# A change to a kernel

A Trainium2 kernel in raw Bass. Each change is traced through the code before it is run; then its result is given, and at the end why.

## The inputs

From the reference program:

~~~python
D_MODEL = 2048
BATCH = 1
SEQ = 512
DEPTH = 1
N_MIXERS = 2
NSA_HEADS = 16
NSA_GROUPS = 4
NSA_HEAD_DIM = 128
NSA_REP = NSA_HEADS // NSA_GROUPS
CMP_LEN = 32
CMP_STRIDE = 16
SEL_BLOCK = 64
N_SELECT = 16
WINDOW = 512
Q_BLOCK = 128
NSA_IN = NSA_HEADS * NSA_HEAD_DIM + 6 * NSA_GROUPS * NSA_HEAD_DIM + 3 * NSA_HEADS
ML_HEADS = 8
ML_V_DIM = D_MODEL // ML_HEADS
ML_QK_DIM = ML_V_DIM // 2
ML_CHUNK = 64
ML_IN = 2 * ML_HEADS * ML_QK_DIM + 2 * ML_HEADS * ML_V_DIM + 2 * ML_HEADS
D_FF = -(-8 * D_MODEL // (3 * 256)) * 256
EPS = 1e-6
NEG_INIT = -1e30
kernel_name = 'hybrid_nsa_mlstm_swiglu_trunk'
_drawn_inputs = setup_inputs
def setup_inputs(seed: int = 0) -> dict:
    key = jax.random.key(seed)
    ks = jax.random.split(key, 24)
    n_nsa = sum(1 for i in range(DEPTH) if i % N_MIXERS == 0)
    n_ml = sum(1 for i in range(DEPTH) if i % N_MIXERS == 1)
    dh = NSA_HEAD_DIM
    f32 = jnp.float32
    def nrm(k, shape, scale):
        return jax.random.normal(k, shape, f32) * scale
    f_bias = jnp.linspace(3.0, 6.0, ML_HEADS, dtype=f32)
    b_if = jnp.concatenate([nrm(ks[14], (n_ml, ML_HEADS), 0.1),
                            f_bias[None, :] + nrm(ks[15], (n_ml, ML_HEADS), 0.1)], axis=-1)
    return {
        'x': nrm(ks[0], (BATCH, SEQ, D_MODEL), 1.0),
        'norm_mix_g': 1.0 + nrm(ks[1], (DEPTH, D_MODEL), 0.02),
        'norm_ffn_g': 1.0 + nrm(ks[2], (DEPTH, D_MODEL), 0.02),
        'nsa_w_in': nrm(ks[3], (n_nsa, D_MODEL, NSA_IN), D_MODEL ** -0.5),
        'nsa_b_gate': nrm(ks[4], (n_nsa, 3 * NSA_HEADS), 0.1),
        'nsa_q_norm_g': 1.0 + nrm(ks[5], (n_nsa, dh), 0.02),
        'nsa_k_norm_g': 1.0 + nrm(ks[6], (n_nsa, 3, dh), 0.02),
        'nsa_cmp_pos': nrm(ks[7], (n_nsa, 2, CMP_LEN, dh), 0.1),
        'nsa_cmp_w1': nrm(ks[8], (n_nsa, 2, CMP_LEN * dh, dh), (CMP_LEN * dh) ** -0.5),
        'nsa_cmp_b1': nrm(ks[9], (n_nsa, 2, dh), 0.02),
        'nsa_cmp_w2': nrm(ks[10], (n_nsa, 2, dh, dh), dh ** -0.5),
        'nsa_w_out': nrm(ks[11], (n_nsa, NSA_HEADS * dh, D_MODEL), (NSA_HEADS * dh) ** -0.5),
        'ml_w_in': nrm(ks[12], (n_ml, D_MODEL, ML_IN), D_MODEL ** -0.5),
        'ml_b_if': b_if,
        'ml_out_norm_g': 1.0 + nrm(ks[13], (n_ml, ML_HEADS * ML_V_DIM), 0.02),
        'ml_w_out': nrm(ks[16], (n_ml, ML_HEADS * ML_V_DIM, D_MODEL), (ML_HEADS * ML_V_DIM) ** -0.5),
        'ffn_w_gate': nrm(ks[17], (DEPTH, D_MODEL, D_FF), D_MODEL ** -0.5),
        'ffn_w_up': nrm(ks[18], (DEPTH, D_MODEL, D_FF), D_MODEL ** -0.5),
        'ffn_w_down': nrm(ks[19], (DEPTH, D_FF, D_MODEL), D_FF ** -0.5),
    }
def setup_inputs(seed=0):
    import zlib
    import numpy as np
    out = dict(_drawn_inputs(seed))
    spreads = {}
    factors = {'norm_mix_g': 8.0,
     'norm_ffn_g': 3.832,
     'nsa_b_gate': 7.011,
     'nsa_q_norm_g': 8.0,
     'nsa_k_norm_g': 8.0,
     'nsa_cmp_b1': 8.0}
    for name, (base, spread) in spreads.items():
        noise = np.random.default_rng([zlib.crc32(name.encode()), seed]).standard_normal(out[name].shape)
        drawn = base * np.exp(spread * noise) if base else spread * noise
        out[name] = __import__('jax').numpy.asarray(drawn.astype(out[name].dtype))
    for name, factor in factors.items():
        out[name] = (out[name] * factor).astype(out[name].dtype)
    return out
~~~

## The kernel

This version passes the check below. Parts that the changes do not touch are left out, as marked.

~~~python
import concourse.bass as bass
from concourse import mybir
from contextlib import ExitStack
P = 128
S, D = 512, 2048
HEADS, GROUPS, DH = 16, 4, 128
REP = HEADS // GROUPS
CMP_LEN, CMP_STRIDE = 32, 16
N_CMP = (S - CMP_LEN) // CMP_STRIDE + 1
CPAD = 32
SEL_BLOCK, N_SELECT, WINDOW = 64, 16, 512
D_FF = 5632
# ... lines 13 to 55 left out
def nsa_swiglu_block(nc, x, mix_g, ffn_g, w_in, b_gate, q_g, k_g, cmp_pos, cmp_w1, cmp_b1, cmp_w2,
# ... lines 57 to 61 left out
    with ctx:
# ... lines 63 to 66 left out
        def sem(name):
            return ctx.enter_context(nc.semaphore(name))
# ... lines 69 to 75 left out
        qh, ql = sb("qh", [P, REP, S], f32r), sb("ql", [P, REP, S], f32r)
# ... lines 77 to 96 left out
        hdn3 = over("hdn3", [P, GROUPS, 3, CPAD], pt_at + 1536)
        rows = over("rows", [P, P], pt_at + 3072)
        sq = sb("sq", [P, 2, S])
        diag = sq[:, :, :].rearrange("p a s -> p (a s)").rearrange("p (j c) -> p j c", c=P)
        rbc = over("rbc", [P, S], nc.sbuf_base - 4 * S)
        ident = sb("ident", [P, P])
        inv128 = sb("inv128", [P, P])
        neg_half = sb("neg_half", [P, 1])
        causal = sb("causal", [P, S], bf16)
        causal_cmp = sb("causal_cmp", [P, TT, CPAD], bf16)
        cols = sb("cols", [P, 72])
        gains = sb("gains", [P, 3])
        bgate = sb("bgate", [P, NG])
        gates = sb("gates", [P, TT, NG])
        gates_g = sb("gates_g", [P, TT, 3 * REP])
        hb = sb("hb", [P, 2])
        kch, kcl = sb("kch", [P, GROUPS, CPAD], f32r), sb("kcl", [P, GROUPS, CPAD], f32r)
        kcg = sb("kcg", [P, 2, CPAD], f32r)
        pc3 = sb("pc3", [P, TT, 3, CPAD])
        vc, vcg = sb("vc", [3 * CPAD, GROUPS, DH], f32r), sb("vcg", [3 * CPAD, DH], f32r)
        pc = sb("pc", [P, REP * TT, CPAD])
        ptc = sb("ptc", [3 * CPAD, S], f32r)
        rqs, rqn, nrq = (sb(n, [P, REP * TT]) for n in ("rqs", "rqn", "nrq"))
        krr = sb("krr", [P, 8])
        ss, rr = sb("ss", [P, 16]), sb("rr", [P, 4])
        cmx, csum = sb("cmx", [P, REP * TT]), sb("csum", [P, REP * TT])
        nb, sums, wgt = (sb(n, [P, 2]) for n in ("nb", "sums", "wgt"))
        ps = ctx.enter_context(nc.psum_tensor("ps", [P, 8, S], f32))
        def bank(b):
            return ps[:, b, :]
        rows_loaded, gain_loaded, gain2_loaded = sem("rows_loaded"), sem("gain_loaded"), sem("gain2_loaded")
        w2_loaded, bgate_loaded = sem("w2_loaded"), sem("bgate_loaded")
        x_loaded = [sem(f"x_loaded{t}") for t in range(TT)]
        x2_loaded = sem("x2_loaded")
        raw_loaded = [sem(f"raw_loaded{i}") for i in range(RAW)]
        hi_ready, lo_ready, units_used = sem("hi_ready"), sem("lo_ready"), sem("units_used")
        zeroed, consts_ready = sem("zeroed"), sem("consts_ready")
        vector_done = sem("vector_done")
        ones_ready, gain_banks, gain_ready = sem("ones_ready"), sem("gain_banks"), sem("gain_ready")
        ss_done, rms_den, rms_root, h_ready = sem("ss_done"), sem("rms_den"), sem("rms_root"), sem("h_ready")
        hT_banks, hT_hi, hT_lo = sem("hT_banks"), sem("hT_hi"), sem("hT_lo")
        rowsT_done, cols_ready, pos_hi, pos_lo = sem("rowsT_done"), sem("cols_ready"), sem("pos_hi"), sem("pos_lo")
        gateT_copied, gates_done = sem("gateT_copied"), sem("gates_done")
        gate_arg, gate_exp, gates_ready = sem("gate_arg"), sem("gate_exp"), sem("gates_ready")
        c_hi, c_lo, hb_ready, gelu_done = sem("c_hi"), sem("c_lo"), sem("hb_ready"), sem("gelu_done")
        kc_done, kc_sq, kc_raw, kcsum_done, kc_den = (sem(n) for n in ("kc_done", "kc_sq", "kc_raw", "kcsum_done", "kc_den"))
        kc_root, kc_diag, kcb_done, kc_norm = sem("kc_root"), sem("kc_diag"), sem("kcb_done"), sem("kc_norm")
        kc_hi, kc_lo, vc_done, vc_hi, vc_ready = (sem(n) for n in ("kc_hi", "kc_lo", "vc_done", "vc_hi", "vc_ready"))
        vst_ready, ksq_ready, kst_ready, ksum_done = sem("vst_ready"), sem("ksq_ready"), sem("kst_ready"), sem("ksum_done")
        first_halves = sem("first_halves")
# ... lines 147 to 153 stand in the diff
        ot_hi, ot_lo, own_hi, own_lo = sem("ot_hi"), sem("ot_lo"), sem("own_hi"), sem("own_lo")
        x2_staged, x2a_added, x2b_added, x2_sq = sem("x2_staged"), sem("x2a_added"), sem("x2b_added"), sem("x2_sq")
        h2_ready, h2T_banks, h2T_hi, h2T_lo = sem("h2_ready"), sem("h2T_banks"), sem("h2T_hi"), sem("h2T_lo")
        r2_den, r2_root, r2_diag, rb_done = sem("r2_den"), sem("r2_root"), sem("r2_diag"), sem("rb_done")
        gs_ready, silu_done, m_ready, m_hi, m_lo = (sem(n) for n in ("gs_ready", "silu_done", "m_ready", "m_hi", "m_lo"))
        tile_done, m_tile = sem("tile_done"), sem("m_tile")
        down_loaded = [sem(f"down_loaded{i}") for i in range(4)]
        t3_loaded, t3_summed, t1_summed = sem("t3_loaded"), sem("t3_summed"), sem("t1_summed")
        sums_ready, m_sums = sem("sums_ready"), sem("m_sums")
        y_added, stored = sem("y_added"), sem("stored")
        w_in_v = w_in[0].rearrange("(q k p) c -> q p k c", k=4, p=P)
        w_in_8 = w_in[0].rearrange("(q k p) c -> q p k c", k=8, p=P)
        w_gate_v = w_gate[0].rearrange("(q k p) c -> q p k c", k=4, p=P)
        w_up_v = w_up[0].rearrange("(q k p) c -> q p k c", k=4, p=P)
        w1_v = cmp_w1[0].rearrange("t (j l p) c -> t j p l c", l=8, p=P)
        w_out_v = w_out[0].rearrange("(q k p) c -> q p k c", k=4, p=P)
        w_down_v = w_down[0].rearrange("(s b c p) n -> c p s b n", b=2, c=2, p=P)
        def wait(eng, s, base, per=0, i=0):
            eng.wait_ge(s, i * per + base if per else base)
        def late(fill, j):
            return ended(w for w in fill[j] if w % 8 != 7) + (ended(w for w in fill[j - 1] if w % 8 == 7) if j else [])
        def part_halves(fill, j):
            return [(w // 8, w % 2) for w in fill[j] if w % 8 >= 6]
        def ended(halves):
            return [w // 2 for w in halves if w % 2]
        class Own:
            def __init__(self, eng):
                self.eng, self.base, self.local, self.per, self.i = eng, 0, 0, 0, 0
            def done(self, ins):
                ins.then_inc(vector_done, 1)
                self.local += 1
            def settle(self):
                wait(self.eng, vector_done, self.base + self.local, self.per, self.i)
            def enter(self, i, per):
                self.base += self.local
                self.local, self.per, self.i = 0, per, i
            def leave(self, turns):
                assert self.local == self.per, (self.local, self.per)
                self.base += turns * self.per
                self.local, self.per, self.i = 0, 0, 0
        H_BANKS = [0, 1, 2, 3, 4, 5, 6, 7, 2, 3, 4, 5, 6, 7, 2, 3]
        def proj_bank(p, part):
            return 2 if isinstance(p, int) and p == 0 and part % 2 == 0 else 6
        def pt_tiles(i, pt):
            t, bk = i % TT, bank(4 + i % 2)
            if t < TT - 1:
                return [(pt[:, t:t + 3 * t + 1:3, :], bk[:, 0:(t + 1) * P].rearrange("p (k c) -> p k c", c=P))]
            return [(pt[:, t:t + 7:3, :], bk[:, 0:t * P].rearrange("p (k c) -> p k c", c=P)),
                    (pt[:, PT_AT[t] + t, :], bk[:, t * P:(t + 1) * P])]
        def down_bank(j):
# ... lines 204 to 210 left out
        def _(sp):
# ... lines 212 to 222 left out
            def group_units(first, per, g, g1):
                for b, (ca, cb) in enumerate(((KVCOL[3], KVCOL[5]), (KVCOL[2], KVCOL[4]))):
                    for q in range(4):
                        n = first + 4 * b + q
                        unit(n, column_halves(n, w_in_v[q][:, :, bass.ds(g1 * DH + ca, DH)],
                                              w_in_v[q][:, :, bass.ds(g1 * DH + cb, DH)]), per, g)
                for b in range(2):
                    for q in range(4):
                        n = first + 8 + 4 * b + q
                        unit(n, k_halves(n, w_in_v[q][:, :, bass.ds(g1 * (REP * DH) + (QCOL + b * 256), 256)], 4),
# ... lines 233 to 259 left out
            def up_unit(n, s, i, j):
                b, q, w = j // 8, j % 8 // 2, (w_gate_v, w_up_v)[j % 2]
                src = w[q][:, :, bass.ds(i * 1024 + s * 512 + b * 256, 256)]
                for dst, half in k_halves(n, src, 4):
                    sp.dma_start(dst, half).then_inc(raw_loaded[n % RAW], 16)
            def down_block(r, s, i, quad):
                dst, done = (t3[:, :], t3_loaded) if r == W12_COPY else (down[:, r, :], down_loaded[r])
                r = 1 if r == W12_COPY else r
                c, col = r // 2, quad * 1024 + r % 2 * 512
                for b in range(2):
                    src = w_down_v[c][:, bass.ds(i * 2 + s, 1), b, col:col + 512].rearrange("p s n -> p (s n)")
                    sp.dma_start(dst[:, b * 512:(b + 1) * 512], src).then_inc(done, 16)
# ... lines 272 to 297 left out
            for quad in range(2):
                for done, row, half in ((2, 0, 0), (5, 2, 1), (6, 0, 1), (7, 2, 0)):
                    at = (slice(None), slice(row, row + 2), slice(quad * 1024 + half * 512, quad * 1024 + half * 512 + 512))
                    sp.wait_ge(y_added, (SLABS - 1) * DOWN + quad * QUAD + done)
# ... lines 302 to 304 left out
        def _(pool):
# ... lines 306 to 315 left out
            pool.memset(kch[:, :, :].bitcast(f32), 0.0).then_inc(zeroed, 1)
            pool.memset(kcl[:, :, :].bitcast(f32), 0.0).then_inc(zeroed, 1)
# ... lines 318 to 328 left out
            def inverse_root(ap, done):
                n, m = ap.shape
                pool.tensor_tensor(ap, ap, neg_half[0:n, 0:1].to_broadcast([n, m]), ALU.pow).then_inc(done, 1)
# ... lines 332 to 361 left out
        def _(act):
# ... lines 363 to 394 left out
            for ty in range(2):
                for j in range(CMP_UNITS):
# ... lines 397 to 409 left out
                    if n == CMP_UNITS + 7:
                        act.wait_ge(kc_norm, 1)
                        copy(kch[:, :, 0:N_CMP], sq[:, 0, 0:NC4].rearrange("p (c g) -> p g c", g=GROUPS))\
# ... lines 413 to 472 left out
            def attention(g, fill, tail, last):
                def compressed_exp():
                    wait(act, cs_ready, 1, 1, g)
                    nc.scalar.activation(pc[:, :, :], pc[:, :, :], ACT.Exp).then_inc(c_exp, 1)
# ... lines 477 to 485 left out
                        wait(act, pv_done, i // TT, 2 * REP, g)
                    for dst, src in pt_tiles(i, pth):
                        last = copy(dst, src)
                    last.then_inc(pt_hi, 1)
                def head_out(h):
                    wait(act, pv_done, 2 * (h + 1), 2 * REP, g)
                    if last:
                        copy(hTh[:, OWN + h, :], bank(1)).then_inc(own_hi, 1)
                    else:
                        copy(ot[:, bass.ds(g * REP + h, 1), :].rearrange("p a b -> p (a b)"), bank(1))\
                            .then_inc(o_ready, 1)
                def first_out(q):
                    copy(hTh[:, 2 * q:2 * q + 2, :], ot[:, 2 * q:2 * q + 2, :]).then_inc(ot_hi, 1)
                def after(j):
                    return ended(fill[j]) if last else late(fill, j)
                def stage(u, half):
                    c = u // 3
                    act.wait_ge(units_used, A0 + u + 1)
                    if half == 0 and c == 0:
                        act.wait_ge(k_lo, GROUPS)
                    elif half == 0 and c == 1:
                        act.wait_ge(v_lo, GROUPS)
                    elif half == 0:
                        act.wait_ge(x2a_added, 2 * c - 2)
                    copy((vst if c % 2 else kst)[:, half, :], bank(6 + half)).then_inc(x2_staged, 1)
                def splits(units):
                    for u in units:
                        if last and u % 3 == 2:
                            stage(u, 0)
                            stage(u, 1)
                        if last:
                            split(A0 + u + RING)
                        else:
                            split(P0 + P_UNITS + u + RING, P_UNITS, g)
                if last:
                    act.wait_ge(o_ready, OWN)
                    first_out(0)
                    first_out(1)
                probs(0)
                compressed_exp()
                if last:
                    for q in range(2, OWN // 2):
                        first_out(q)
                for i in range(1, STEPS + 1):
                    if i < STEPS:
                        probs(i)
                    if i == 1:
                        splits(ended(HEAD_FILL))
                    j = i - 1
                    if j % 8 == 0 and j < STEPS:
# ... lines 536 to 547 stand in the diff
                            keys_split(g + 1)
                if not last:
                    part_out(P_UNITS, g + 1, g + 1, 3, 1)
                head_out(REP - 1)
                splits(ended(tail + [END_A] if last else tail))
                if not last:
                    values_split(g + 1)
            for g in range(LAST):
                attention(g, FILL_P, TAIL_P, False)
            attention(LAST, FILL_A, TAIL_A, True)
            def hidden_part(c):
                for kk in range(4):
                    act.wait_ge(h2T_banks, 4 * c + kk + 1)
                    copy(hTh[:, 4 * c + kk, :], bank(kk + 4 * (c == 3))).then_inc(h2T_hi, 1)
            for c in range(4):
                split(B0 + 2 * c + RING)
                if c:
                    hidden_part(c - 1)
                split(B0 + 2 * c + 1 + RING)
                for t in range(TT):
                    act.wait_ge(x2b_added, 4 * c + 4)
                    if c or t:
                        act.wait_ge(x2_sq, 4 * c + t)
                    nc.scalar.activation(pbuf[:, 0, :], x2[:, t, c * 512:(c + 1) * 512], ACT.Square,
                                         accum_out=ss[:, 4 * c + t:4 * c + t + 1]).then_inc(x2_sq, 1)
            def up_split(n, s, i, j):
                r = F0 + s * G_UNITS + j
                wait(act, raw_loaded[r % RAW], 32 * (r // RAW + 1), 64 * G_UNITS // RAW, i)
                wait(act, units_used, n - RING + 1, 2 * TURN, i)
                copy(wh[:, n % RING, :], raw[:, r % RAW, :]).then_inc(hi_ready, 1)
            def down_split(n, s, i, j):
                turn, o = 2 * (s - 1) + j // QUAD, j % QUAD
                if o in (0, 1, 5):
                    r = (0, 2, 0, 0, 0, 3)[o]
                    wait(act, down_loaded[r], 32 * (turn + 1), 128, i)
                    src = down[:, r, :]
                elif o in (3, 4):
                    src, done = ((down[:, 1, :], t1_summed), (t3[:, :], t3_summed))[o - 3]
                    wait(act, done, 16 * (turn + 1), 64, i)
                else:
                    src, done = (down[:, 0, :], T2_DONE) if o == 2 else (down[:, 2, :], T4_DONE)
                    wait(act, sums_ready, 2 * turn + done, 8, i)
                wait(act, units_used, n - RING + 1, 2 * TURN, i)
                copy(wh[:, n % RING, :], src).then_inc(hi_ready, 1)
            def slab(order, after, n0, s, i):
                ahead = [(s, e) for e in order] + [(s + 1, e) for e in after]
                for p, (kind, j) in enumerate(order):
                    if s == 0 and j == 1:
                        hidden_part(3)
                    if kind == "g" and j in (6, 14):
# ... lines 598 to 623 left out
        def _(dve):
            own = Own(dve)
            def lo(dst, src, hi, done):
                nc.vector.tensor_tensor(dst, src, hi.bitcast(f32), ALU.subtract).then_inc(done, 1)
# ... lines 628 to 661 left out
            for ty in range(2):
                for j in range(CMP_UNITS):
                    n = ty * CMP_UNITS + j
                    if n == 4:
# ... lines 666 to 668 left out
                        own.done(nc.vector.tensor_scalar(gains[:, :], cols[:, 67:70], cols[:, 66:67], None, ALU.mult))
# ... lines 670 to 701 left out
                    if n == CMP_UNITS + 8:
                        dve.wait_ge(kc_hi, 1)
                        lo(kcl[:, :, 0:N_CMP], sq[:, 0, 0:NC4].rearrange("p (c g) -> p g c", g=GROUPS),
                           kch[:, :, 0:N_CMP], kc_lo)
                    if j == CMP_UNITS - 1:
                        dve.wait_ge(units_used, n + 1)
                        own.done(nc.vector.tensor_tensor(hb[:, ty:ty + 1], bank(4)[:, 0:1], cols[:, 64 + ty:65 + ty],
# ... lines 709 to 729 left out
            def queries_out(p, h0, half):
                wait(dve, qsq_ready, h0 + half + 1, 4, p)
                lo(ql[:, h0 + half, :], bank(proj_bank(p, 2 + h0 // 2) + half), qh[:, h0 + half, :], q_lo)
            def part_out(p, part, half):
                if part == 1:
                    keys_out(p, half)
                if part > 1:
                    queries_out(p, 2 * part - 4, half)
            def queries_den(p, h0):
                wait(dve, qsum_done, h0 // 2 + 1, 2, p)
                at = slice(h0 * TT, (h0 + 2) * TT)
                nc.vector.tensor_scalar(rqn[:, at], bank(0 if h0 == 0 else 5)[:, at], EPS, float(DH), ALU.add, ALU.mult)\
                    .then_inc(q_den, 1)
            def keys_split(p):
                wait(dve, k_hi, 1, 1, p)
                lo(kl[:, :, :], kst[:, :, :], kh[:, :, :], k_lo)
            def values_split(p):
                wait(dve, v_hi, 1, 1, p)
                lo(vl[:, :, :].rearrange("p t c -> p (t c)"), vst[:, :, :].rearrange("p a s -> p (a s)"),
                   vh[:, :, :].rearrange("p t c -> p (t c)"), v_lo)
            for u in range(P_UNITS):
                if u % 4 == 3:
                    for half in range(2):
                        part_out(0, u // 4, half)
                if u == 8:
                    keys_den(0)
                if u == 9:
                    keys_diag(0)
                if u == 10:
                    keys_norm(0, 0)
                    keys_norm(0, 1)
                if u == 13:
                    queries_den(0, 0)
                split(P0 + u + RING)
                if u == 1:
                    dve.wait_ge(vc_hi, 1)
                    at = vc[CPAD:2 * CPAD, :, :].rearrange("p g d -> p (g d)")
                    lo(at, bank(5)[CPAD:2 * CPAD, :], at, vc_ready)
                if u == 2:
                    dve.wait_ge(gates_done, 1)
                    dve.wait_ge(bgate_loaded, 16)
                    nc.vector.tensor_tensor(gates[:, :, :], bank(4).rearrange("p (t c) -> p t c", t=TT)[:, :, P - NG:P],
                                            bgate[:, :].rearrange("p (a c) -> p a c", a=1).to_broadcast([P, TT, NG]),
                                            ALU.add).then_inc(gate_arg, 1)
                if u == 3:
                    dve.wait_ge(gate_exp, 1)
                    own.done(nc.vector.tensor_scalar_add(gates[:, :, :], gates[:, :, :], 1.0))
                    own.settle()
                    nc.vector.reciprocal(gates[:, :, :], gates[:, :, :]).then_inc(gates_ready, 1)
                if u == 12:
                    keys_split(0)
# ... lines 781 to 791 stand in the diff
                queries_den(g, 2)
                values_split(g)
                def first_out(q):
                    dve.wait_ge(ot_hi, q + 1)
                    lo(hTl[:, 2 * q:2 * q + 2, :], ot[:, 2 * q:2 * q + 2, :], hTh[:, 2 * q:2 * q + 2, :], ot_lo)
                def after(j):
                    return ended(fill[j]) if last else late(fill, j)
                def splits(units):
                    for u in units:
                        if last and u % 3 == 2:
                            if u == 2:
                                dve.wait_ge(x2_loaded, 16 * TT)
                            c = u // 3
                            for b in range(2):
                                dve.wait_ge(x2_staged, 2 * c + b + 1)
                                at, src = x2[:, 2 * b:2 * b + 2, c * 256:(c + 1) * 256], (vst if c % 2 else kst)[:, b, :]
                                nc.vector.tensor_tensor(at, at, src.rearrange("p (t c) -> p t c", t=2), ALU.add)\
                                    .then_inc(x2a_added, 1)
                        if last:
                            split(A0 + u + RING)
                        else:
                            split(P0 + P_UNITS + u + RING, P_UNITS, g)
                if last:
                    first_out(0)
                    first_out(1)
                wait(dve, rqn_ready, 2, 2, g)
                own.done(nc.vector.tensor_scalar(nrq[:, :], rqn[:, :], -1.0, None, ALU.mult))
                own.settle()
                wait(dve, s_done, 1, STEPS, g)
                own.done(nc.vector.tensor_copy(rqs[:, :], rqn[:, :]))
                def each(ap):
                    return ap.rearrange("p (i a) -> p i a", a=1).to_broadcast([P, REP * TT, CPAD])
                def compressed_scores():
                    sc = ps[:, 0:2, :].rearrange("p b (i n c) -> p (b i) n c", n=2, c=CPAD)
                    wait(dve, cs_done, 1, 1, g)
                    for h in range(REP):
                        at = slice(h * TT, (h + 1) * TT)
                        last_ = nc.vector.tensor_tensor(pc[:, at, :], sc[:, at, 1, :], causal_cmp[:, :, :], ALU.add)
                    own.done(last_)
                    own.settle()
                    own.done(nc.vector.tensor_tensor(pc[:, :, :], pc[:, :, :], sc[:, :, 0, :], ALU.add))
                    own.settle()
                    own.done(nc.vector.reduce_max(cmx[:, :], pc[:, :, :], axis=AX.X))
                    own.settle()
                    own.done(nc.vector.tensor_scalar_max(cmx[:, :], cmx[:, :], FLOOR))
                    own.settle()
                    own.done(nc.vector.tensor_tensor(pc[:, :, :], pc[:, :, :], each(cmx[:, :]), ALU.subtract))
                    own.settle()
                    nc.vector.tensor_tensor(pc[:, :, :], pc[:, :, :], each(rqs[:, :]), ALU.mult).then_inc(cs_ready, 1)
                def compressed_thrice(h):
# ... lines 842 to 844 left out
                    nc.vector.tensor_tensor(
                        pc3[:, :, :, :], pc[:, at, :].rearrange("p t (a c) -> p t a c", a=1).to_broadcast([P, TT, 3, CPAD]),
                        csum[:, at].rearrange("p (t a b) -> p t a b", a=1, b=1).to_broadcast([P, TT, 3, CPAD]),
                        ALU.mult).then_inc(pc_ready, 1)
                def compressed_weigh():
                    wait(dve, c_exp, 1, 1, g)
                    own.done(nc.vector.reduce_sum(csum[:, :], pc[:, :, :], axis=AX.X))
                    own.settle()
                    own.done(nc.vector.tensor_scalar_max(csum[:, :], csum[:, :], 1e-30))
                    own.settle()
                    own.done(nc.vector.reciprocal(csum[:, :], csum[:, :]))
                    own.settle()
                    gate3 = gates_g[:, :, :].rearrange("p t (h b) -> p h t b", b=3)
                    own.done(nc.vector.tensor_tensor(csum[:, :].rearrange("p (h t) -> p h t", h=REP),
# ... lines 859 to 867 left out
                def weigh(i):
                    h, b, t = i // (2 * TT), i // TT % 2, i % TT
                    nk, e = (t + 1) * P, slice(i % 2, i % 2 + 1)
                    wait(dve, exp_done, i + 1, STEPS, g)
                    own.done(nc.vector.tensor_scalar_max(wgt[:, e], sums[:, e], 1e-30))
                    own.settle()
                    own.done(nc.vector.reciprocal(wgt[:, e], wgt[:, e]))
                    own.settle()
                    gate = gates_g[:, t, 3 * h + 1 + b:3 * h + 2 + b]
                    if i == 0:
                        wait(dve, s_done, 2, STEPS, g)
                    nc.vector.tensor_scalar(pbuf[:, i % 2, 0:nk], pbuf[:, i % 2, 0:nk], wgt[:, e], gate, ALU.mult, ALU.mult)\
                        .then_inc(p_ready, 1)
                def pt_part(i):
                    wait(dve, pt_hi, i + 1, STEPS, g)
                    if i + 2 < STEPS:
                        wait(dve, s_done, i + 3, STEPS, g)
                    for (dst, src), (hi, _) in zip(pt_tiles(i, ptl), pt_tiles(i, pth)):
                        last_ = nc.vector.tensor_tensor(dst, src, hi.bitcast(f32), ALU.subtract)
                    last_.then_inc(pt_lo, 1)
                maximum(0)
                compressed_scores()
                if last:
                    for q in range(2, OWN // 2):
                        first_out(q)
                for i in range(1, STEPS + 2):
                    if i <= STEPS:
                        weigh(i - 1)
                    if i % 8 == 2:
                        wait(dve, ptc_hi, i // 8 + 1, REP, g)
                        at = ptc[2 * CPAD:, :]
                        lo(at, bank(0)[2 * CPAD:3 * CPAD, :], at, ptc_ready)
                    if i >= 2:
                        pt_part(i - 2)
                    if i < STEPS:
                        maximum(i)
                    if i == 1:
                        compressed_weigh()
                        splits(ended(HEAD_FILL))
                    if i % 8 == 7 and i < STEPS - 1:
                        compressed_thrice(i // 8 + 1)
                    if i < 2:
                        continue
                    j = i - 2
                    if last and j >= 8 and j % 8 == 0:
                        dve.wait_ge(own_hi, j // 8)
                        lo(hTl[:, OWN + j // 8 - 1, :], bank(1), hTh[:, OWN + j // 8 - 1, :], own_lo)
                    if not last:
                        for part, half in part_halves(fill, j):
                            part_out(g + 1, part, half)
# ... lines 918 to 923 stand in the diff
                        keys_diag(g + 1)
                    if j == KB_AT - 1:
                        keys_norm(g + 1, 0)
                    if j == KB2_AT - 1:
                        keys_norm(g + 1, 1)
                    if j == QSUM_AT - 1:
                        queries_den(g + 1, 0)
                    if j == KSPLIT_AT:
                        keys_split(g + 1)
                if last:
                    dve.wait_ge(own_hi, REP)
                    lo(hTl[:, OWN + REP - 1, :], bank(1), hTh[:, OWN + REP - 1, :], own_lo)
                else:
                    part_out(g + 1, 3, 1)
                splits(ended(tail + [END_A] if last else tail))
            for g in range(LAST):
                attention(g, FILL_P, TAIL_P, False)
            attention(LAST, FILL_A, TAIL_A, True)
            def hidden_part(c):
                for kk in range(4):
                    dve.wait_ge(h2T_hi, 4 * c + kk + 1)
                    lo(hTl[:, 4 * c + kk, :], bank(kk + 4 * (c == 3)), hTh[:, 4 * c + kk, :], h2T_lo)
            for c in range(4):
                for half in range(2):
                    u = 2 * c + half
                    dve.wait_ge(units_used, B0 + u + 1)
                    for b in range(2):
                        at = x2[:, 2 * b:2 * b + 2, u * 256:(u + 1) * 256]
                        nc.vector.tensor_tensor(at, at, bank(4 + 2 * half + b).rearrange("p (t c) -> p t c", t=2),
                                                ALU.add).then_inc(x2b_added, 1)
                    if half == 0:
                        split(B0 + u + RING)
                        if c:
                            hidden_part(c - 1)
                if c == 0:
                    dve.wait_ge(gain2_loaded, 16)
                if c >= 2:
                    dve.wait_ge(h2T_banks, 4 * (c - 1))
                dve.wait_ge(x2b_added, 4 * c + 4)
                nc.vector.tensor_tensor(h_rows[:, c % 2, :, :], x2[:, :, c * 512:(c + 1) * 512],
                                        gain_row[:, c * 512:(c + 1) * 512].rearrange("p (a d) -> p a d", a=1)
                                        .to_broadcast([P, TT, 512]), ALU.mult).then_inc(h2_ready, 1)
                split(B0 + 2 * c + 1 + RING)
            dve.wait_ge(x2_sq, 16)
            own.done(nc.vector.reduce_sum(rr[:, :], ss[:, :].rearrange("p (c t) -> p t c", t=TT), axis=AX.X))
            own.settle()
            own.done(nc.vector.tensor_scalar(rr[:, :], rr[:, :], 1.0 / D, EPS, ALU.mult, ALU.add))
            own.settle()
            nc.vector.tensor_scalar(rr[:, :], rr[:, :], P ** -2.0, None, ALU.mult).then_inc(r2_den, 1)
            dve.wait_ge(r2_root, 1)
# ... lines 974 to 1002 left out
            def slab(order, after, n0, s, i):
                ahead = [(s, e) for e in order] + [(s + 1, e) for e in after]
                both = rbc[:, :].rearrange("p (a c) -> p a c", a=1).to_broadcast([P, 2, S])
                for p, (kind, j) in enumerate(order):
# ... lines 1007 to 1011 left out
                    if s == 0 and j == 4:
                        dve.wait_ge(rb_done, 1)
                        own.done(nc.vector.tensor_copy(rbc[:, :], bank(4)))
# ... lines 1015 to 1019 left out
                    if kind == "g" and j in (7, 15):
                        if (s, j) == LAST_UNIT:
                            dve.wait_ge(tile_done, 1)
                            own.done(nc.vector.tensor_tensor(ffn_work[:, 2, :], ps[:, 6, :], rbc[:, :], ALU.mult))
# ... lines 1024 to 1033 left out
                        own.done(nc.vector.tensor_tensor(ffn_work[:, tiles, :],
# ... lines 1035 to 1039 left out
                    for b in range(2):
                        if (kind, j) == operands_at(order, 8 * b + 7):
# ... lines 1042 to 1047 left out
                            own.done(nc.vector.tensor_tensor(s1, m0b, m1b, ALU.subtract))
                            own.done(nc.vector.tensor_tensor(s3, m0a, m0b, ALU.subtract))
# ... lines 1050 to 1053 left out
                            own.done(nc.vector.tensor_tensor(s2, s1, m0a, ALU.subtract))
# ... lines 1055 to 1073 left out
        def _(pe):
# ... lines 1075 to 1192 left out
            def proj_half(u, half, per, i, p):
# ... lines 1194 to 1203 left out
                else:
# ... lines 1205 to 1208 left out
                    if u == 12:
                        wait(pe, q_lo, half + 1, 4, p)
                bk = proj_bank(p, u // 4) + half
                if u < 4:
                    tokens_half(n, u % 4, half, bk)
                else:
                    columns_half(n, u % 4, half, bk)
            def keys_sums(p):
                wait(pe, ksq_ready, 2, 2, p)
                for j in range(8):
                    last = mm(bank(0)[:, j:j + 1], sq[:, j // TT, j % TT * P:(j % TT + 1) * P], inv128[:, 0:1], True, True)
                last.then_inc(ksum_done, 1)
            def keys_bcast(p, b):
                wait(pe, kdiag_ready, 1, 1, p)
                if b:
                    wait(pe, k_norm, 1, 2, p)
                for t in range(TT):
                    last = mm(bank(0)[:, t * P:(t + 1) * P], inv128[:, :], diag[:, b * TT + t, :], True, True)
                last.then_inc(kb_done, 1)
            def queries_sums(p, h0):
                wait(pe, qsq_ready, h0 + 2, 4, p)
                for h in (h0, h0 + 1):
                    for t in range(TT):
                        last = mm(bank(0 if h0 == 0 else 5)[:, h * TT + t:h * TT + t + 1], sq[:, h - h0, t * P:(t + 1) * P],
                                  inv128[:, 0:1], True, True)
                last.then_inc(qsum_done, 1)
            for u in range(P_UNITS):
                if u == 1:
                    pe.wait_ge(gelu_done, 2)
                    pe.wait_ge(gateT_copied, 1)
                    for grp in range(GROUPS):
                        last = mm(bank(5)[0:3 * CPAD, grp * DH:(grp + 1) * DH],
                                  hdn3[:, grp, :, :].rearrange("p r c -> p (r c)"), w2[:, 1, :], True, True)
                    last.then_inc(vc_done, 1)
                if u == 2:
                    for t in range(TT):
                        last = nc.tensor.transpose(bank(4)[:, t * P:(t + 1) * P], pbuf[:, 0, t * P:(t + 1) * P],
                                                   ident[:, :])
                    last.then_inc(gates_done, 1)
                for half in range(2):
                    proj_half(u, half, 0, 0, 0)
                if u == 8:
                    keys_sums(0)
                if u == 9:
                    keys_bcast(0, 0)
                if u == 10:
                    keys_bcast(0, 1)
                if u == 12:
                    wait(pe, k_norm, 2)
# ... lines 1258 to 1264 stand in the diff
                    else:
                        pe.wait_ge(v_hi, 1)
                    for i in range(REP * TT):
                        h, t = i // TT, i % TT
                        ts, at = slice(t * P, (t + 1) * P), i % 8 * 2 * CPAD
                        mm(bank(i // 8)[:, at:at + 2 * CPAD], qh[:, h, ts], kcg[:, :, :].rearrange("p n c -> p (n c)"),
                           start=True)
                        last = mm(bank(i // 8)[:, at:at + CPAD], ql[:, h, ts], kcg[:, 0, :], stop=True)
                    last.then_inc(cs_done, 1)
                def scores(i):
                    h, b, t = i // (2 * TT), i // TT % 2, i % TT
                    ts, nk, bk = slice(t * P, (t + 1) * P), (t + 1) * P, bank(2 + i % 2)
                    if i >= 2:
                        wait(pe, nb_ready, i - 1, STEPS, g)
                    mm3(bk[:, 0:nk], (qh[:, h, ts], ql[:, h, ts]), (kh[:, b, 0:nk], kl[:, b, 0:nk]), True, True)\
                        .then_inc(s_done, 1)
                def values(m):
                    h, b = m // 2, m % 2
                    if m == 0:
                        wait(pe, v_lo, 1, 1, g)
                    if b == 0:
                        wait(pe, ptc_ready, h + 1, REP, g)
                        if h and last_group:
# ... lines 1288 to 1293 stand in the diff
                        vs, at = slice(b * DH, (b + 1) * DH), slice(PT_AT[k] + k, PT_AT[k] + TT)
                        last = mm3(bank(1)[:, k * P:], (vh[:, k, vs], vl[:, k, vs]),
                                   (pth[:, at, :].rearrange("p t c -> p (t c)"), ptl[:, at, :].rearrange("p t c -> p (t c)")),
                                   False, b == 1 and k == TT - 1)
                    last.then_inc(pv_done, 1)
                def filler(w):
                    u, half = w // 2, w % 2
                    if u == 0:
                        wait(pe, q_lo, 3 + half, 4, g)
                    if not last_group:
                        proj_half(u, half, P_UNITS, g + 1, g + 1)
                        return
                    c, q = u // 3, u % 3
                    if half == 0:
                        arrive(A0 + u)
                        if c == 0:
                            pe.wait_ge(ot_lo, 2 * q + 2)
                    if q == 0 and c:
                        pe.wait_ge(x2_staged, 2 * (c - 1) + half + 1)
                    tokens_half(A0 + u, q, half, 6 + half, 12)
                wait(pe, k_lo, 1, 1, g)
                wait(pe, q_lo, 2, 4, g)
                scores(0)
                scores(1)
                if not last_group:
                    filler(HEAD_FILL[0])
                queries_sums(g, 2)
                if not last_group:
                    filler(HEAD_FILL[1])
                compressed_scores()
                for w in HEAD_FILL[0 if last_group else 2:]:
                    filler(w)
                for i in range(STEPS):
                    t = i % TT
                    if i > TT and t == 1:
                        values(i // TT - 1)
                    for w in fill[i]:
                        filler(w)
                    if i % 8 == 0:
                        h = i // 8
                        wait(pe, pc_ready, h + 1, REP, g)
                        if h:
                            wait(pe, ptc_ready, h, REP, g)
                        if not last_group and h == 2:
                            wait(pe, k_den, 1, 1, g + 1)
                        if not last_group and h == 3:
                            wait(pe, k_norm, 2, 2, g + 1)
                        for tt in range(TT):
                            last = nc.tensor.transpose(bank(0)[0:3 * CPAD, tt * P:(tt + 1) * P],
                                                       pc3[:, tt, :, :].rearrange("p r c -> p (r c)"), ident[:, :])
# ... lines 1344 to 1479 left out
~~~

## The check

Each version is built for the chip and then run in the instruction-level simulator with its race detector on. The run must end, and the outputs must be finite and agree with the reference within bounds. A version can fail by a data race, a semaphore race, a deadlock, NaN or inf, wrong values, a read of memory that it has not written, or a refusal by the build. The simulator fills memory that was never written with NaN and refuses most reads of bytes that still belong to an earlier tile. The race detector takes semaphore waits and drains, with what follows from them, as order. Queue order serves between TensorE's matmuls and transposes, except in the row-tile case below; on another engine it does not order a compute instruction's write after an earlier compute instruction's read, whatever the distance. It also counts as data races, when nothing orders them, two engines on one PSUM bank and 32-partition quadrant, reads included; two matmuls from different row tiles of one tiling mode into one bank and quadrant; and two Pool instructions in which different Q7 cores both read or both write the same 16 partitions, the cores being counted from each operand's start partition. A wait on an engine's compute instruction covers its earlier compute instructions. Most reads of SBUF or PSUM bytes last written under another tensor's name are refused, padding included.

## Change 1, to the kernel above

~~~diff
--- before.py
+++ after.py
@@ -147,7 +147,7 @@
         k_den, k_root, kdiag_ready, kb_done, k_norm = (sem(n) for n in ("k_den", "k_root", "kdiag_ready", "kb_done", "k_norm"))
         q_hi, q_lo, qsq_ready, qsum_done = sem("q_hi"), sem("q_lo"), sem("qsq_ready"), sem("qsum_done")
         q_den, rqn_ready, k_hi, k_lo, v_hi, v_lo = (sem(n) for n in ("q_den", "rqn_ready", "k_hi", "k_lo", "v_hi", "v_lo"))
-        group_ready, cs_done, cs_ready, c_exp, pc_ready = (sem(n) for n in ("group_ready", "cs_done", "cs_ready", "c_exp", "pc_ready"))
+        kcg_ready, group_ready, cs_done, cs_ready, c_exp, pc_ready = (sem(n) for n in ("kcg_ready", "group_ready", "cs_done", "cs_ready", "c_exp", "pc_ready"))
         trc_done, ptc_hi, ptc_ready = sem("trc_done"), sem("ptc_hi"), sem("ptc_ready")
         s_done, nb_ready, exp_done, p_ready = sem("s_done"), sem("nb_ready"), sem("exp_done"), sem("p_ready")
         tr_done, pt_hi, pt_lo, pv_done, o_ready = (sem(n) for n in ("tr_done", "pt_hi", "pt_lo", "pv_done", "o_ready"))
@@ -536,12 +536,12 @@
                         wait(act, trc_done, j // 8 + 1, REP, g)
                         copy(ptc[:, :], bank(0)[0:3 * CPAD, :]).then_inc(ptc_hi, 1)
                     pt_part(j)
-                    if j >= 8 and j % 8 == 0:
-                        head_out(j // 8 - 1)
                     if not last:
                         for part, half in part_halves(fill, j):
                             part_out(P_UNITS, g + 1, g + 1, part, half)
                     splits(after(j))
+                    if j >= 8 and j % 8 == 0:
+                        head_out(j // 8 - 1)
                     if not last:
                         if j == KSPLIT_AT:
                             wait(act, s_done, STEPS, STEPS, g)
@@ -781,11 +781,12 @@
             dve.wait_ge(vc_ready, 1)
             dve.wait_ge(kc_lo, 1)
             dve.wait_ge(gates_ready, 1)
+            def compressed_keys(g):
+                own.done(nc.vector.tensor_copy(kcg[:, 0, :], kch[:, g, :].bitcast(f32)))
+                nc.vector.tensor_copy(kcg[:, 1, :], kcl[:, g, :].bitcast(f32)).then_inc(kcg_ready, 1)
             def attention(g, fill, tail, last):
-                own.done(nc.vector.tensor_copy(kcg[:, 0, :], kch[:, bass.ds(g, 1), :].bitcast(f32)
-                                               .rearrange("p a c -> p (a c)")))
-                own.done(nc.vector.tensor_copy(kcg[:, 1, :], kcl[:, bass.ds(g, 1), :].bitcast(f32)
-                                               .rearrange("p a c -> p (a c)")))
+                if g == 0:
+                    compressed_keys(g)
                 own.done(nc.vector.tensor_copy(gates_g[:, :, :], gates[:, :, bass.ds(g * (3 * REP), 3 * REP)]))
                 nc.vector.tensor_copy(vcg[:, :], vc[:, bass.ds(g, 1), :].bitcast(f32).rearrange("p a d -> p (a d)"))\
                     .then_inc(group_ready, 1)
@@ -918,6 +919,9 @@
                     splits(after(j))
                     if last:
                         continue
+                    if j == 3:
+                        dve.wait_ge(cs_done, g + 1)
+                        compressed_keys(g + 1)
                     if j == KSUM_AT - 1:
                         keys_den(g + 1)
                     if j == KSUM_AT:
@@ -1258,7 +1262,7 @@
                     queries_sums(0, 0)
             def attention(g, fill, tail, last_group):
                 def compressed_scores():
-                    wait(pe, group_ready, 1, 1, g)
+                    wait(pe, kcg_ready, 1, 1, g)
                     wait(pe, q_den, 1, 2, g)
                     if g:
                         pe.wait_ge(o_ready, g * REP)
@@ -1288,6 +1292,8 @@
                             pe.wait_ge(own_lo, h)
                         elif h:
                             wait(pe, o_ready, h, REP, g)
+                        if h == 0:
+                            wait(pe, group_ready, 1, 1, g)
                         mm(bank(1), vcg[:, :], ptc[:, :], start=True)
                     wait(pe, pt_lo, TT * (m + 1), STEPS, g)
                     for k in range(TT):
~~~

### Trace

1. The hunks in order.
 - Semaphores: `kcg_ready` is added.
 - ACT loop: `head_out(j // 8 - 1)` (bank 1, `ot` or `hTh`, `o_ready`/`own_hi`) moves behind `part_out` and `splits(after(j))`.
 - DVE start of `attention`: the two `kcg` copies become `compressed_keys(g)`, run there only for g = 0. The second copy increments `kcg_ready`. `group_ready` stays on the `vcg` copy.
 - DVE at j = 3, groups that are not last: `dve.wait_ge(cs_done, g + 1)`, then `compressed_keys(g + 1)`.
 - PE `compressed_scores`: `group_ready` becomes `kcg_ready`.
 - PE `values`: for h = 0 a `group_ready` wait stands before the matmul on `vcg`.

2. Counts of `kcg_ready`. Group 0 gives 1 at its start, and j = 3 of group 0 gives 2, of group 1 gives 3, of group 2 gives 4. PE waits for `g + 1`: 1, 2, 3, 4. The last group hits `if last: continue` and adds none. Every increment is from DVE, so the counts meet.

3. Operands. `g` is a Python integer (`for g in range(LAST)`), so `kch[:, g, :]` is [128, 32], like `kcg[:, 0, :]`. Both are in SBUF, read as f32 and written as f32r, as the old copies were. `kch` and `kcl` are filled before the first read: DVE waits for `kc_hi` before its `lo`, and `dve.wait_ge(kc_lo, 1)` stands before `attention`. The padding column comes from the Pool memsets. The operands are legal.

4. Does the early overwrite of `kcg` meet PE's reads? All of them are in `compressed_scores`, whose last matmul increments `cs_done` once per group. At j = 3 of group 1, DVE waits for `cs_done` 2, which covers the reads of group 1. The earlier copies were seen by PE through `kcg_ready`. Group 0's wait for 1 works likewise. Can that wait hang? DVE passed `wait(dve, cs_done, 1, 1, g)` in its own `compressed_scores` long before j = 3, so it is already met.

5. The ACT move at j = 8. `head_out(0)` needs `pv_done` 2, which comes from `values(1)` at PE i = 9. The splits now in front need units ended in `fill[8]` or earlier, which PE runs at i = 8. PE needs `o_ready` or `own_lo` for this head only in `values(2)`, at i = 13. No wait closes a loop there. At j = 16 and 24 the same distances hold: `values(3)` at i = 17 with its consumer at 21, and `values(5)` at i = 25 with its consumer at 29.

6. In the last group DVE waits for `own_hi` before its splits of the same j, while ACT now splits first. Could ACT's `stage` need a DVE add behind that wait? `x2a_added` 2c - 2 is given by chunk c - 2, six units earlier. `FILL_A` is left out, but 24 units over 32 steps make six ending in one step implausible. No printed line shows a cycle. The DVE `lo` on bank 1 still follows `own_hi`, so ACT and DVE do not meet in that bank.

7. `part_out` now comes before `head_out` on ACT. Its wait is in unprinted lines. The old `pv_done` wait concerned values one PE step later. The printed schedule gives `part_out` no dependence on `ot` or bank 1.

8. The moved `group_ready` wait and `vcg`. `values(0)` is the first reader of `vcg` in the group and waits for `group_ready` g + 1 directly before `mm(bank(1), vcg[:, :], ...)`. `values(1)` and later follow on the queue. `vcg` itself is covered.

9. What else did the old wait cover? In DVE order `group_ready` of group g stands behind the whole end of group g - 1, including `part_out(g + 1, 3, 1)`. That call is `queries_out(p, 2, 1)`, which writes `ql[:, 3, :]` and raises `q_lo` to 4 for the next p. The new `kcg_ready` value for group g is raised at j = 3 of group g - 1, well before that write. `compressed_scores` reads `ql[:, h, ts]` for h = 0 to 3, since `for i in range(REP * TT)` runs 16 trips with h = i // 4. Trips 12 to 15 read head 3.

10. Groups 1 and 2. PE waits `q_lo` 2, does `scores(0)` and `scores(1)`, and then runs `filler(HEAD_FILL[0])`, `queries_sums(g, 2)` and `filler(HEAD_FILL[1])` before `compressed_scores()`. With unit 0's two halves there, `wait(pe, q_lo, 3 + half, 4, g)` demands 3 and then 4. Head 3 is covered in those groups, and in group 0 likewise.

11. Group 3, `last_group` true. Both early fillers are skipped by `if not last_group:`, and every filler runs after `compressed_scores()` (`HEAD_FILL[0 if last_group else 2:]`). The waits left before the reads are:
 - `k_lo` 4, from `keys_split` at `KSPLIT_AT`, inside the loop and before `part_out(3, 3, 1)`.
 - `q_lo` 4·3 + 2 = 14. Head 3's increment is the 16th.
 - `qsq_ready` 16, from ACT. DVE's write of `ql[:, 3, :]` itself waits for this value, so it comes after it.
 - `kcg_ready` 4, from j = 3 of group 2.
 - `q_den` 7, from `queries_den(3, 0)` at `QSUM_AT - 1` in the loop.
 - `o_ready` 12, from ACT's `head_out(3)`, which waits for `pv_done` of `values(7)`. That needs `pt_lo` 32 from DVE's `pt_part(31)`, which is also before `part_out(3, 3, 1)`.

12. Is there an indirect route through weight units? DVE's tail splits come after that `part_out`, but they prepare units a ring ahead, and PE in group 3 takes no new unit before `compressed_scores`. The end of PE's group body is left out and could hold another wait. The printed `q_lo` 3 and 4 waits inside `filler` suggest it does not. `queries_den(3, 2)`, which would cover the write, raises `q_den` to 8, while PE asks for 7.

13. So PE's `ql[:, 3, ts]` read in group 3 has no order with DVE's subtract writing `ql[:, 3, :]`. The old `group_ready` 4 wait supplied exactly that order. These are two engines on the same SBUF bytes, so the detector reports it whatever the timing. Old low parts would shift the values only slightly, so the race is the more certain sign.

14. Weighing. Counts, operands, the `kcg` rewrite and the ACT move close. The dropped coverage of `ql` head 3 in the last group does not. The forecast is a data race between DVE's last `queries_out` and PE's last `compressed_scores`. The remaining doubt lies in the unprinted PE lines.

Verdict before the run: it fails with a data race (chance of passing: 10 in 100).

### Result

The version failed with a data race.

~~~text
RaceCondition: Single-core race (core 0)
READ(ql) without proper synchronization with prior op WRITE(ql) which is DVE instruction #916, but this READ is only synchronized with DVE instructions through #915.
Prior Instruction I-5150 : DVE TensorTensor wait:S[qsq_ready]>=15 out=[dt.float32r@ql_set+1024:[[2048, 128], [1, 512]]] in=[dt.float32@ps_set+3072:[[4096, 128], [1, 512]], dt.float32@qh_set+1024:[[2048, 128], [1, 512]]] op=AluOpType.subtract  update:S[q_lo]++1
Current Instruction I-11107 :  PE Matmult out=[dt.float32@ps_set+512:[[4096, 128], [1, 32]]] in=[dt.float32r@kcg_set:[[64, 128], [1, 32]], dt.float32r@ql_set+1024:[[2048, 128], [1, 128]]] start_tensor_calc=False stop_tensor_calc=True tile_size=(128, 128) tile_position=(0, 0) 
~~~

## Trying a fix

Steps 11 and 13 find the lost order, but name only head 3. The write waits for `qsq_ready` 15 = 4·3 + 2 + 0 + 1 and reads bank 6 (3072 / 512): it is `queries_out(3, 2, 0)`. The read at `ql` + 1024 into bank 1 is trip i = 8, so both belong to head 2. Its `q_lo` increment is the 15th, yet PE in group 3 has waited only for 14, and its other waits reach DVE #915, one instruction short of #916. Replacing the `group_ready` wait by `kcg_ready` set this off, and head 3, the 16th increment, is exposed likewise. A repair has to order both low parts before the reads. Waiting for `q_lo` 4 of the group in `compressed_scores` does that for every group and leaves `kcg_ready` early; restoring `group_ready` there would undo the change.

~~~diff
--- before.py
+++ after.py
@@ -1264,4 +1264,5 @@
                 def compressed_scores():
                     wait(pe, kcg_ready, 1, 1, g)
+                    wait(pe, q_lo, 4, 4, g)
                     wait(pe, q_den, 1, 2, g)
                     if g:
~~~

The wait asks for 4, 8, 12 and 16, exactly the increments through head 3 of each group, so heads 2 and 3 are ordered. DVE's last increment needs `qsq_ready` 4g + 4, which PE's `queries_sums(g, 2)` has already awaited, so no new cycle is seen. The printed bank 0 and 1 reads are covered by `q_den`, `ptc_ready` and `o_ready`. The moved `head_out` in the last group, which the first fault may have kept unseen, is the main remaining risk. Chance of passing: 85 in 100.

The patched version passed the check.

The run confirms that no race is left in this check, so the moved `head_out`, the forecast's main risk, passed too, though no run tested it alone; the patched version was not run on a chip. The patch cures the fault. In group 3 it adds the missing order; in group 0, and likely in 1 and 2, that order stood already. It gives up no part of the change, and no other printed place needs mending.

## Why change 1 failed

The rule that decides the case is in the message and in the Trainium skill's architecture overview: engines run independently, and unsynchronised access to shared memory is a real hazard. Before the change, the DVE copy that raised `group_ready` 4 stood after all of group 2's `part_out` calls, so one wait covered `kcg` and `ql` together. A chip could read stale low parts (not run).

The trace in hindsight. The forecast of a data race was right, and the cause is the one the trace reached. Steps 9 and 11 decided it: the old `group_ready` coverage of `part_out`, then the remaining waits in group 3, with `q_lo` at 14.

Step 14 holds for DVE's last `queries_out`, since head 3 is uncovered by the same count, but it is too narrow: the reported write is the call before the last, for head 2, and step 9 looked at head 3 only. Step 11's `pt_lo` 32 is the count within group 2. The wait there asks 96 (2·32 + 32), which changes nothing in the argument.

Steps 6, 7, 10 and 12 rested on left-out lines (`FILL_A`, ACT's `part_out`, `HEAD_FILL`, PE's group end). The failing run settles step 12's doubt: no unseen wait covers the reported write. The patched version keeps the ACT move, so the doubts of steps 6 and 7 end too for this check.

To carry over. When a wait is swapped for a semaphore raised earlier on the same engine, list every read and write after the earlier increment up to and including the instruction of the later one, with those of other engines that its waits in between cover, and check each access behind the old wait that conflicts with one of them. Do so especially in the last group, where conditional fillers and their waits are skipped.
